# A change to a kernel

A Trainium2 kernel in Tile. Each change is traced through the code before it is run; then its result is given, and at the end why.

## The inputs

From the reference program:

~~~python
D_MODEL = 1024
BATCH = 1
SEQ = 256
DEPTH = 1
N_MEM = 256
NORM_EPS = 1e-6
NEG_INF = -1e30
MIX_WIDTH = D_MODEL
MOBA_WIDTH = MIX_WIDTH // 2
RET_WIDTH = MIX_WIDTH - MOBA_WIDTH
MOBA_HEAD_DIM = 64
MOBA_HEADS = MOBA_WIDTH // MOBA_HEAD_DIM
MOBA_BLOCK = 256
MOBA_TOPK = 3
MOBA_Q_BLOCK = 32
ROPE_THETA = 500000.0
ROPE_DIM = MOBA_HEAD_DIM // 4
RET_HEADS = 4
RET_V_DIM = RET_WIDTH // RET_HEADS
RET_QK_DIM = RET_V_DIM // 2
RET_CHUNK = 128
RET_THETA = 10000.0
CROSS_HEADS = 4
CROSS_HEAD_DIM = D_MODEL // CROSS_HEADS
D_FF = -(-8 * D_MODEL // (3 * 256)) * 256
W_MQ = MOBA_WIDTH
W_MK = MOBA_WIDTH
W_MV = MOBA_WIDTH
W_RQ = RET_HEADS * RET_QK_DIM
W_RK = RET_HEADS * RET_QK_DIM
W_RV = RET_WIDTH
W_RG = RET_WIDTH
IN_PROJ_WIDTH = W_MQ + W_MK + W_MV + W_RQ + W_RK + W_RV + W_RG
kernel_name = "hymba_moba_retnet_sandwich_layer"
_drawn_inputs = setup_inputs
def setup_inputs(seed: int = 0) -> dict:
    key = jax.random.key(seed)
    ks = jax.random.split(key, 16)
    def w(k, shape, fan_in):
        return jax.random.normal(k, shape, jnp.float32) * (fan_in ** -0.5)
    def gain(k):
        return 1.0 + 0.05 * jax.random.normal(k, (DEPTH, D_MODEL), jnp.float32)
    return {
        "x": jax.random.normal(ks[0], (BATCH, SEQ, D_MODEL), jnp.float32),
        "mem": jax.random.normal(ks[1], (BATCH, N_MEM, D_MODEL), jnp.float32),
        "g_pre_mix": gain(ks[2]),
        "w_in": w(ks[3], (DEPTH, D_MODEL, IN_PROJ_WIDTH), D_MODEL),
        "w_out": w(ks[4], (DEPTH, MIX_WIDTH, D_MODEL), MIX_WIDTH),
        "g_post_mix": gain(ks[5]),
        "g_pre_cross": gain(ks[6]),
        "g_mem": gain(ks[7]),
        "w_cq": w(ks[8], (DEPTH, D_MODEL, D_MODEL), D_MODEL),
        "w_ckv": w(ks[9], (DEPTH, D_MODEL, 2 * D_MODEL), D_MODEL),
        "w_co": w(ks[10], (DEPTH, D_MODEL, D_MODEL), D_MODEL),
        "g_post_cross": gain(ks[11]),
        "g_pre_ffn": gain(ks[12]),
        "w_gate_up": w(ks[13], (DEPTH, D_MODEL, 2 * D_FF), D_MODEL),
        "w_down": w(ks[14], (DEPTH, D_FF, D_MODEL), D_FF),
        "g_post_ffn": gain(ks[15]),
    }
def setup_inputs(seed=0):
    import zlib
    import numpy as np
    out = dict(_drawn_inputs(seed))
    spreads = {}
    factors = {}
    for name, (base, spread) in spreads.items():
        noise = np.random.default_rng([zlib.crc32(name.encode()), seed]).standard_normal(out[name].shape)
        drawn = base * np.exp(spread * noise) if base else spread * noise
        out[name] = __import__('jax').numpy.asarray(drawn.astype(out[name].dtype))
    for name, factor in factors.items():
        out[name] = (out[name] * factor).astype(out[name].dtype)
    return out
~~~

## The kernel

This version passes the check below. Parts that the changes do not touch are left out, as marked.

~~~python
from contextlib import ExitStack
import concourse.bass as bass
import concourse.tile as tile
from concourse import mybir
from concourse._compat import with_exitstack
F32 = mybir.dt.float32
F32R = mybir.dt.float32r
BF16 = mybir.dt.bfloat16
AF = mybir.ActivationFunctionType
ALU = mybir.AluOpType
AX = mybir.AxisListType
P = 128
D = 1024
EPS = 1e-6
MOBA_HEADS = 8
RET_HEADS = 4
CROSS_HEADS = 4
RING = 9
RAW = 6
FFN_Q = 64
HOMES = {1: ('kT', 'ret', 'qv', '21'), 2: ('qv', 'kT', 'ret', '21'), 3: ('qv', 'kT', 'ret', '21'), 4: ('kT', 'qv', 'ret', '12')}
SEVEN = tuple(HOMES)
ON_CHIP = (3, 4, 2, 1)
HOME_LOADS = "late-pool"
USE = 'r20 r21 d0 1:1 d1 1:2 1:5 d2 1:6 1:3 d3 1:7 d20 1:4 2:1 d21 2:2 d4 2:5 2:6 2:3 2:7 d5 2:4 3:1 3:2 d7 d9 d6 d8 3:5 3:6 3:3 3:7 d10 3:4 d11 d12 d13 d14 4:1 4:5 4:2 4:6 4:3 4:7 d15 4:4'.split()
SPLIT = 'r20 r21 d0 1:1 1:2 d1 1:5 d2 1:3 1:6 d3 1:7 1:4 d20 2:1 2:2 d4 d21 2:5 2:3 2:6 2:4 2:7 d5 3:2 3:1 d7 d6 d9 d8 3:5 3:3 3:6 3:4 3:7 d10 d12 d11 d14 d13 4:1 4:2 4:5 4:6 4:3 d15 4:7 4:4'.split()
DOWN_END = (16, 17, 18, 19)
FIRST_OUT = (0, 512, 768, 1024)
LAST_OUT = (0, 768, 1024)
ROW_TILES = tuple(int(what[1:]) for what in USE if what[0] == "r")
ROWS_AT = FFN_Q + 8
SEVEN_AT = ROWS_AT + 2 * len(ROW_TILES)
DOWN_AT = SEVEN_AT + 8 * len(SEVEN)
WAIT = {
    "cpb0": 2, "cpb1": 1, "cpv0": 7, "cpv1": 1, "cu0": 3, "cu1": 4, "ex_c0": 2, "ex_c1": 1, "ex_m00": 0,
    "ex_m10": 0, "ex_m11": 5, "f0_0": 8, "f0_1": 5, "g_add": 1, "g_silu": 5, "gate0": 3, "gate1": 6,
    "gp1": 5, "gp2": 0, "k_add": 0, "k_hl": 3, "lag": 2, "ret": 9, "low": 6, "mq": 0, "mb": 0, "mrow": 4, "ms": 21, "mst": 5,
    "nm_c0": 6, "nm_c1": 7, "nm_m00": 5, "nm_m10": 5, "nm_m11": 5, "pace": 58, "pv1": 2, "q_hl": 1, "ro0": 7,
    "ro1": 8, "rope_k0": 4, "rope_k1": 10, "rope_q0": 5, "rope_q1": 8, "rope_r0": 4, "rope_r1": 9, "rs": 0,
    "sc_c0": 0, "sc_c1": 0, "u0": 4, "u1": 3, "u2": 2, "u_add": 4, "u_mul": 4, "u_hl": 4, "xa_cross0": 0, "xa_cross1": 1,
    "xa_mix0": 8, "xa_mix1": 4, "near": 18, "now": 5, "sum": 3, "ts": 2, "ts0": 1, "ts1": 3, "s_silu": 4, "s_t0": 4, "s_mul": 1, "s_t1": 1, "xd": 4, "xh_cross0": 1, "xh_cross1": 1, "xh_mix0": 2, "xh_mix1": 2, "xn0": 2, "xn1": 2, "hold0": 1, "hold": 2, "hold_low": 3,
    "xs": 11, "fg0": 4, "fg1": 0, "xw_cross0": 4, "xw_cross1": 3, "xw_mix0": 4, "xw_mix1": 0,
}
WARM = 9
EARLY = 4
C_ID, C_MASK, C_MCOS, C_MSIN, C_RCOS, C_RSIN, C_DEC, C_END = 0, 128, 384, 416, 448, 576, 704, 1728
@with_exitstack
def tile_hybrid_layer(
    ctx: ExitStack,
    tc: tile.TileContext,
    gx: bass.AP,
    memT: bass.AP,
    x: bass.AP,
    mem: bass.AP,
    gpost: bass.AP,
    consts: bass.AP,
    weights: bass.AP,
    out: bass.AP,
):
    nc = tc.nc
    ctx.enter_context(tc.manual_schedule())
    cpool = ctx.enter_context(tc.tile_pool(name="cpool", bufs=1))
    hlp = ctx.enter_context(tc.tile_pool(name="hlp", bufs=RING))
    rawp = ctx.enter_context(tc.tile_pool(name="rawp", bufs=RAW))
    stp = ctx.enter_context(tc.tile_pool(name="stp", bufs=1))
    t2k = ctx.enter_context(tc.tile_pool(name="t2k", bufs=7))
    p4 = ctx.enter_context(tc.tile_pool(name="p4", bufs=2))
    pt4 = ctx.enter_context(tc.tile_pool(name="pt4", bufs=3))
    actp = ctx.enter_context(tc.tile_pool(name="actp", bufs=1))
    sm = ctx.enter_context(tc.tile_pool(name="sm", bufs=12))
    psS = ctx.enter_context(tc.tile_pool(name="psS", bufs=1, space=bass.MemoryType.PSUM))
    psB = ctx.enter_context(tc.tile_pool(name="psB", bufs=3, space=bass.MemoryType.PSUM))
    psC = ctx.enter_context(tc.tile_pool(name="psC", bufs=1, space=bass.MemoryType.PSUM))
    def tok(t):
        return slice(t * P, (t + 1) * P)
    def tmp2k(name):
        return t2k.tile([P, 512], F32, tag="t2k", name=name)
    def small(name):
        return sm.tile([P, 8], F32, tag="sm", name=name)
    turn = [0]
    def accS(name, slot=None):
        if slot is None:
            slot = turn[0]
            turn[0] = (slot + 1) % 4
        return psS.tile([P, 512], F32, tag=f"S{slot}", name=name)
    def accB(name):
        return psB.tile([P, 512], F32, tag="B", name=name)
    def accC(name):
        return psC.tile([P, 4, P], F32, tag="C", name=name)
    cst = cpool.tile([P, C_DEC], F32, tag="cst", name="cst")
    xg = cpool.tile([P, 288], F32, tag="xg", name="xg")
    gp = xg[:, 0:32].rearrange("p (g k) -> p g k", g=4)
    x_sb = cpool.tile([P, 2, D], F32, tag="x", name="x_sb")
    junk = cpool.tile([P, D], BF16, tag="junk", name="junk")
    mhalf = cpool.tile([P, 8], F32, tag="mhalf", name="mhalf")
    ident = cst[:, C_ID:C_ID + P]
    mcos = cst[:, C_MCOS:C_MCOS + 32].rearrange("p (t d) -> p t d", t=2)
    msin = cst[:, C_MSIN:C_MSIN + 32].rearrange("p (t d) -> p t d", t=2)
    rcos = cst[:, C_RCOS:C_RCOS + 128].rearrange("p (t d) -> p t d", t=2)
    rsin = cst[:, C_RSIN:C_RSIN + 128].rearrange("p (t d) -> p t d", t=2)
    T = {}
    rstd = {}
    emitted = set()
    def need(*keys):
        missing = [k for k in keys if k not in emitted]
        assert not missing, missing
    def st_tile(name, tag):
        T[f"{name}_k"] = stp.tile([P, 8, 512], F32R, tag=tag, name=name)
        T[name] = T[f"{name}_k"].rearrange("p k (s m) -> p s k m", s=2)
    raws, hls = {}, {}
    items = [("w", q) for q in range(FFN_Q)]
    queue = []
    sums = {}
    def load_home(engine, g, home, part, w):
        if part == 0:
            sums[(g, home)] = actp.tile([P, 2, D], F32, tag=home, name=f"sum_{home}{g}")
        engine.dma_start(sums[(g, home)][:, part, :], weights[w])
    def load_weight():
        if not queue:
            return
        q = queue.pop(0)
        kind, w = items[q][:2]
        if kind == "w":
            raws[q] = rawp.tile([P, D], F32, tag="raw", name=f"raw{q}")
            nc.sync.dma_start(raws[q], weights[w])
        else:
            for key in firsts[q]:
                if key[:2] not in follows:
                    load_home(nc.sync, *key)
            load_weight()
    homes = {}
    ringed = []
    split_at = {}
    ret_kept = [1000, 1000]
    beside = {}
    firsts, follows, released = {}, {}, {}
    def free_home(q, i):
        if len(ringed) < RING or last_use[ringed[-RING]] + WAIT["lag"] <= i:
            return "hl"
        if q >= FFN_Q and ("oT", 7, 1) in emitted:
            for tag in ("qv", "kT", "ret") if q < FFN_Q + 8 else ("ret",) if not ret_kept[0] - WAIT["ret"] < q <= ret_kept[1] else ():
                if tag not in homes or last_use[homes[tag]] + WAIT["lag"] <= i:
                    return tag
        return None
    def split_weight(q, parts=1, home="hl"):
        kind = items[q][0]
        if kind == "w":
            raw = raws.pop(q)
        else:
            g, tag, part = items[q][2:5]
            raw = sums[(g, tag)][:, part, :]
        if home == "hl":
            ringed.append(q)
            h = hlp.tile([P, 2, D], F32R, tag="hl", name=f"hl{q}")
        else:
            homes[home] = q
            h = actp.tile([P, 2, D], F32R, tag=home, name=f"hl{q}")
        w = D // parts
        for i in range(parts):
            n = slice(i * w, (i + 1) * w)
            nc.scalar.activation(h[:, 0, n], raw[:, n], AF.Copy)
            nc.vector.tensor_tensor(out=h[:, 1, n], in0=raw[:, n], in1=h[:, 0, n].bitcast(F32), op=ALU.subtract)
        hls[q] = h
        split_at[q] = step_no[0]
        if kind != "w":
            plus, more = items[q][5:7]
            if plus is not None:
                nc.vector.tensor_tensor(out=raw, in0=raw, in1=sums[(g, plus)][:, part, :], op=ALU.add)
            if more is not None:
                nc.gpsimd.dma_start(raw, weights[more], accum_op=ALU.add)
            for key in released.get(q, ()):
                load_home(nc.gpsimd if HOME_LOADS == "late-pool" else nc.sync, *key)
        if kind == "w":
            load_weight()
    def inv_rms(key, ss0, ss1=None, n=1):
        v = small(f"v_{key}")
        if ss1 is None:
            nc.vector.tensor_scalar(v[:, :n], ss0, EPS, None, op0=ALU.add)
        else:
            nc.vector.tensor_scalar(v[:, :n], ss0, ss1, EPS, op0=ALU.add, op1=ALU.add)
        r = cpool.tile([P, 8], F32, tag=f"r_{key}", name=f"r_{key}")
        nc.gpsimd.tensor_tensor(out=r[:, :n], in0=v[:, :n], in1=mhalf[:, :n], op=ALU.pow)
        rstd[key] = r
        return r
    def mean_square(dst, src, n):
        nc.scalar.activation(junk[:, :n], src, AF.Square, scale=1.0 / 32.0, accum_out=dst)
    def gain_split(name, g, src, k):
        dst, cols = T[name], slice(0, 256)
        emitted.update(((name, k, 0), (name, k, 1)))
        nc.scalar.activation(dst[:, 0, k, cols], src, AF.Copy, scale=gp[:, g, k:k + 1])
        nc.vector.scalar_tensor_tensor(dst[:, 1, k, cols], src, gp[:, g, k:k + 1], dst[:, 0, k, cols].bitcast(F32),
                                       op0=ALU.mult, op1=ALU.subtract)
    def split4(name, k0, t, c, n=4):
        dst = T[name][:, 0] if name == "fT" else T[name]
        nc.scalar.activation(dst[:, 0, k0:k0 + n, tok(t)], c[:, :n, :], AF.Copy)
        nc.vector.tensor_tensor(out=dst[:, 1, k0:k0 + n, tok(t)], in0=c[:, :n, :],
                                in1=dst[:, 0, k0:k0 + n, tok(t)].bitcast(F32), op=ALU.subtract)
        emitted.update((name, k, t) for k in range(k0, k0 + n))
    def evac(dst, acc, r):
        nc.scalar.activation(dst, acc, AF.Copy, scale=r)
    def row_rms(key):
        T[f"R_{key}"] = cpool.tile([P, 256], F32, tag="R", name=f"R_{key}")
        c = accC(f"c_R_{key}")
        for t in range(2):
            nc.tensor.transpose(c[:, t, :], rstd[f"{key}{t}"][:, 0:1].to_broadcast([P, P]), ident)
        nc.scalar.activation(T[f"R_{key}"], c[:, 0:2, :].rearrange("p t k -> p (t k)"), AF.Copy)
    active = []
    step_no = [0]
    resumed = [0]
    def spawn(gen, wait=0):
        active.append([step_no[0] + wait, gen])
    def run_side():
        for item in list(active):
            while item[0] <= step_no[0]:
                resumed[0] += 1
                try:
                    item[0] = step_no[0] + next(item[1])
                except StopIteration:
                    active.remove(item)
                    break
    def moba_qk(kind, t, acc):
        nat = tmp2k(f"nat_{kind}{t}")
        evac(nat, acc, rstd[f"x{t}"][:, 0:1])
# ... lines 224 to 240 left out
    def softmax_unit(key, n, keys, scale, fill, row=None, finish=None, after=None):
# ... lines 242 to 248 left out
        p = p4.tile([P, D], F32, tag="p4", name=f"p_{key}")
# ... lines 250 to 269 left out
        if finish is None:
            pt = pt4.tile([P, 8, P], F32, tag="pt4", name=f"ptT_{key}")
# ... lines 272 to 283 left out
    def masked_banks(t, g):
        keys = P * (t + 1)
        mask = cst[:, C_MASK + 256 - keys:C_MASK + 256]
        T[f"s_m{t}{g}"] = [accS(f"s_m{t}{g}{e}", e) for e in range(2)]
        wide = mask[:, None, :].to_broadcast([P, 512 // keys, keys])
        one, two = [s.rearrange("p (h k) -> p h k", k=keys) for s in T[f"s_m{t}{g}"]]
        nc.scalar.activation(one, wide, AF.Copy)
        nc.vector.tensor_copy(two, wide)
        yield 0
    def moba_unit(t, g, after=None):
# ... lines 294 to 310 left out
    def moba_units():
        yield from moba_unit(0, 0, masked_banks(1, 0))
        yield WAIT["u1"]
        yield from moba_unit(1, 0, masked_banks(1, 1))
        yield WAIT["u2"]
        yield from moba_unit(1, 1)
# ... lines 317 to 389 left out
        on = tmp2k(f"on{t}")
# ... lines 391 to 395 left out
    def ret_gate(t, acc):
        sg = tmp2k(f"rsg{t}")
        nc.scalar.activation(sg, acc, AF.Silu, scale=rstd[f"x{t}"][:, 0:1])
        on = T[f"ron{t}"]
        nc.vector.tensor_tensor(out=on, in0=on, in1=sg, op=ALU.mult)
        yield WAIT[f"gate{t}"]
        c = accC(f"c_ro{t}")
        for j in range(4):
            nc.tensor.transpose(c[:, j, :], on[:, j * P:(j + 1) * P], ident)
        split4("mixT", 4, t, c)
    posts = {}
    def load_gpost(i, wait=0):
        if wait:
            yield wait
        g = cpool.tile([P, D], F32, tag="gpost", name=f"gpost{i}")
        nc.sync.dma_start(g, gpost[i:i + 1, :].to_broadcast([P, D]))
        T["gpost"] = g
        yield 0
    def post_half(stage, t, half, acc):
        key = f"{stage}{t}"
        if key not in posts:
            posts[key] = (small(f"ss_{key}"), [None, None])
        ss, cg = posts[key]
        mean_square(ss[:, half:half + 1], acc, 512)
        cg[half] = tmp2k(f"cg_{key}{half}")
        nc.vector.tensor_tensor(out=cg[half], in0=acc, in1=T["gpost"][:, half * 512:(half + 1) * 512], op=ALU.mult)
    def post_add(stage, t):
        ss, cg = posts.pop(f"{stage}{t}")
        r = inv_rms(f"p_{stage}{t}", ss[:, 0:1], ss[:, 1:2])
        for half in range(2):
            xs = x_sb[:, t, half * 512:(half + 1) * 512]
            nc.vector.scalar_tensor_tensor(xs, cg[half], r[:, 0:1], xs, op0=ALU.mult, op1=ALU.add)
    def post_and_pre(stage, t, g, dst_name, key):
# ... lines 429 to 434 left out
        dst = T[dst_name]
        src = x_sb[:, t, :]
        if stage == "cross":
            src = p4.tile([P, D], F32, tag="p4", name=f"xn{t}")
# ... lines 439 to 455 left out
        if stage == "cross" and t == 1 and SEVEN:
            spawn(token_sums(), WAIT["ts"])
    def tri(dst, a, b, start, stop):
        nc.tensor.matmul(dst, a[0], b[0], start=start, stop=False, skip_group_check=True)
        nc.tensor.matmul(dst, a[0], b[1], start=False, stop=False, skip_group_check=True)
        nc.tensor.matmul(dst, a[1], b[0], start=False, stop=stop, skip_group_check=True)
    def hi_lo(hi, lo, src):
        nc.scalar.activation(hi, src, AF.Copy)
        nc.vector.tensor_tensor(out=lo, in0=src, in1=hi.bitcast(F32), op=ALU.subtract)
    def half_tiles(name):
        return [pt4.tile([P, 4, 256], F32R, tag="pt4", name=f"{name}{i}") for i in range(2)]
    def cross_unit(t):
        def fill(s):
            qh, ql, kh, kl = T["cqh"], T["cql"], T["ckh"], T["ckl"]
            for h in range(4):
                for kk in range(2):
                    k = 2 * h + kk
                    tri(s[h // 2][:, (h % 2) * 256:(h % 2 + 1) * 256],
                        (qh[:, k, tok(t)], ql[k // 4][:, k % 4, tok(t)]), (kh[:, k, :], kl[:, k, :]), kk == 0, kk == 1)
                if h == 1:
                    yield WAIT[f"sc_c{t}"]
            emitted.add(f"cs{t}")
        def finish(b, src):
            if "pth" not in T:
                need("cs0", "cs1")
                T["pth"] = actp.tile([P, 8, 256], F32R, tag="ret", name="pth")
                T["ptl"] = half_tiles("ptl")
            hi_lo(T["pth"][:, 4 * b:4 * b + 4, tok(t)], T["ptl"][b][:, :, tok(t)], src)
            emitted.add(f"pc{t}{b}")
        return softmax_unit(f"c{t}", 4, 256, 0.0625, fill, rstd[f"x1{t}"], finish)
    def cross_pv(hp):
        need(f"pc0{hp}", f"pc1{hp}")
        for pair in range(2):
            a = accS(f"co{hp}{pair}").rearrange("p (j q) -> p j q", j=2)
            k0 = 4 * hp + 2 * pair
            h = k0 // 2
            for i in range(2):
                n = slice((k0 + i) * P, (k0 + i + 1) * P)
                for mb in range(2):
                    tri(a[:, i, :], (T["cvh"][:, mb, n], T["cvl"][:, mb, n]),
                        (T["pth"][:, 2 * h + mb, :], T["ptl"][hp][:, 2 * pair + mb, :]), mb == 0, mb == 1)
            hi_lo(T["oT"][:, 0, k0:k0 + 2, :], T["oT"][:, 1, k0:k0 + 2, :], a)
            emitted.update(("oT", k0 + i, t) for i in range(2) for t in range(2))
            if pair == 0:
                yield WAIT[f"cpb{hp}"]
    def ffn_up(t, acc):
        f = tmp2k(f"f0_{t}")
        nc.vector.tensor_tensor(out=f, in0=acc, in1=T[f"sg0_{t}"], op=ALU.mult)
        yield WAIT[f"f0_{t}"]
        c = accC(f"c_f0_{t}")
        for i in range(4):
            nc.tensor.transpose(c[:, i, :], f[:, i * P:(i + 1) * P], ident)
        split4("fT", 0, t, c)
    def ffn_gate(t, acc):
        sg = tmp2k(f"sg0_{t}")
        nc.scalar.activation(sg, acc, AF.Silu)
        T[f"sg0_{t}"] = sg
        yield 0
    def ffn_gate_T(i, acc):
        buf = tmp2k(f"sg{i}")
        T[f"sg{i}"] = buf
        sg = buf[:, 0:256]
        nc.scalar.activation(sg, acc[:, 256:512], AF.Copy)
        yield WAIT["g_add"]
        nc.vector.tensor_tensor(out=sg, in0=acc[:, 0:256], in1=sg, op=ALU.add)
        yield WAIT["g_silu"]
        nc.scalar.activation(sg, sg, AF.Silu)
        emitted.add(f"sg{i}")
    def ffn_up_T(i, acc):
        buf = T.pop(f"sg{i}")
        f = buf[:, 256:512]
        nc.scalar.activation(f, acc[:, 256:512], AF.Copy)
        yield WAIT["u_add"]
        nc.vector.tensor_tensor(out=f, in0=acc[:, 0:256], in1=f, op=ALU.add)
        yield WAIT["u_mul"]
        need(f"sg{i}")
        nc.vector.tensor_tensor(out=f, in0=f, in1=buf[:, 0:256], op=ALU.mult)
        yield WAIT["u_hl"]
        if i == 20:
            T["f5"] = p4.tile([P, 2, 2, 256], F32R, tag="p4", name="f5")
        dst = T["f5"] if i >= 20 else T["fT"][:, (i // 4) % 2]
        hi_lo(dst[:, 0, i % 4, :], dst[:, 1, i % 4, :], f)
        emitted.update(("fT", i, t) for t in range(2))
        if i < 20:
            emitted.difference_update(("fT", i - 8, t) for t in range(2))
    def token_sums():
        T["comb"] = [(pt4 if i < 3 else p4).tile([P, 2, 4, P], F32R, tag="pt4" if i < 3 else "p4", name=f"comb{i}")
# ... lines 543 to 548 left out
            nc.vector.tensor_tensor(out=pair, in0=T["x2T"][:, 0, ks, :].bitcast(F32), in1=T["x2T"][:, 1, ks, :].bitcast(F32),
                                    op=ALU.add)
# ... lines 551 to 560 left out
    def token_operand(m, i):
        plain_k = {1: (2 * i, 0), 2: (2 * i + 1, 0), 4: (2 * i + 1, 1)}
        if m in plain_k:
            k, t = plain_k[m]
            return T["x2T"][:, 0, k, tok(t)], T["x2T"][:, 1, k, tok(t)]
        need(f"comb{i}")
        c = {7: 0, 5: 1, 6: 2, 3: 3}[m]
        return T["comb"][i][:, 0, c, :], T["comb"][i][:, 1, c, :]
    def f_store(g, t, f):
        c = accC(f"c_f{g}_{t}")
        for i in range(4):
            nc.tensor.transpose(c[:, i, :], f[:, i * P:(i + 1) * P], ident)
        dst = T["fT"][:, g % 2]
        nc.scalar.activation(dst[:, 0, :, tok(t)], c, AF.Copy)
        nc.vector.tensor_tensor(out=dst[:, 1, :, tok(t)], in0=c, in1=dst[:, 0, :, tok(t)].bitcast(F32), op=ALU.subtract)
        emitted.update(("fT", 4 * g + i, t) for i in range(4))
        emitted.difference_update(("fT", 4 * g - 8 + i, t) for i in range(4))
# ... lines 578 to 605 left out
    def final(t, n):
        nc.sync.dma_start(out[tok(t), n], x_sb[:, t, n])
# ... lines 608 to 630 left out
    def out_done(c, t, acc):
        post_half("mix", t, c, acc)
        if c == 1:
            spawn(post_and_pre("mix", t, 1, "x1T", "x1"))
            if t == 1:
                spawn(load_gpost(1, WAIT["gp1"]))
    def k_done(i, acc):
        kf = tmp2k(f"kf{i}")[:, 0:256]
        nc.scalar.activation(kf, acc[:, 256:512], AF.Copy)
        yield WAIT["k_add"]
        nc.vector.tensor_tensor(out=kf, in0=acc[:, 0:256], in1=kf, op=ALU.add)
        nc.vector.tensor_tensor(out=kf, in0=kf, in1=T["R_mem"], op=ALU.mult)
        yield WAIT["k_hl"]
        hi_lo(T["ckh"][:, i, :], T["ckl"][:, i, :], kf)
    def cq_done(i, acc):
        qf = tmp2k(f"qf{i}")[:, 0:256]
        nc.scalar.activation(qf, acc[:, 256:512], AF.Copy)
        yield WAIT["k_add"]
        nc.vector.tensor_tensor(out=qf, in0=acc[:, 0:256], in1=qf, op=ALU.add)
        yield WAIT["k_hl"] if i < 7 else WAIT["q_hl"]
        hi_lo(T["cqh"][:, i, :], T["cql"][i // 4][:, i % 4, :], qf)
        emitted.add(f"cq{i}")
        if i == 7:
            need(*[f"cq{k}" for k in range(8)])
            for t in range(2):
                spawn(cross_unit(t), WAIT[f"cu{t}"])
    def v_done(c, t, acc):
        if "cvh" not in T:
            need("cs0", "cs1")
            T["cvh"] = actp.tile([P, 2, D], F32R, tag="kT", name="cvh")
            T["cvl"] = actp.tile([P, 2, D], F32R, tag="qv", name="cvl")
        n = slice(c * 512, (c + 1) * 512)
        r = rstd[f"mem{t}"][:, 0:1]
        evac(T["cvh"][:, t, n], acc, r)
        nc.vector.scalar_tensor_tensor(T["cvl"][:, t, n], acc, r, T["cvh"][:, t, n].bitcast(F32), op0=ALU.mult,
                                       op1=ALU.subtract)
        if t == 1:
            spawn(cross_pv(c), WAIT[f"cpv{c}"])
    def co_done(c, t, acc):
        post_half("cross", t, c, acc)
        if c == 1:
            spawn(post_and_pre("cross", t, 3, "x2T", "x2"))
            if t == 1:
                spawn(load_gpost(2, WAIT["gp2"]))
# ... lines 675 to 689 left out
    def last_done(a, b, src):
        if not ends:
            T["cg"] = p4.tile([P, D], F32, tag="p4", name="cg_ffn1")
# ... lines 693 to 708 left out
    nq = [0]
    def col_steps(order, tiles, done, st, skip=0):
        count, seen = {}, {}
        for c, _ in order:
            count[c] = count.get(c, 0) + 1
        base = nq[0]
        nq[0] += len(order)
        seqs = [(i, t) for ts in tiles for i in range(len(order)) for t in ts]
        for i, t in seqs:
            c, kp = order[i]
            s = seen.get((c, t), 0)
            seen[(c, t)] = s + 1
            if i < skip:
                continue
            steps.append(("col", base + i, t, st, kp, (c, t), s == 0, s + 1 == count[c], done))
    def row_steps(tiles, done, st):
        for i in tiles:
            for half in range(2):
                steps.append(("row", nq[0], half, st, i, done))
            nq[0] += 1
    def plain(chunks):
        return [(c, kp) for c in chunks for kp in range(4)]
    both = [(0, 1)]
    first_then = [(0,), (1,)]
    starts = {}
    def mark(name):
        starts[name] = len(steps)
    mark("in")
    early = [(c, kp) for kp in range(4) for c in (0, 1)]
    for q in range(EARLY):
        for c in range(2):
            steps.append(("first", q, c))
            if q == 0 and c == 0:
                steps.append(("none", 0))
    col_steps(early, both, in_done, "xT", EARLY)
    for c in range(2, 6):
        col_steps(plain([c]), both, in_done, "xT")
    mark("out")
    for c in range(2):
        col_steps([(c, kp) for kp in (2, 3, 0, 1)], both, out_done, "mixT")
    mark("k")
    row_steps(range(8), k_done, "memT")
    mark("cq")
    row_steps(range(8), cq_done, "x1T")
    mark("v")
    col_steps(plain([0, 1]), both, v_done, "memT")
    mark("co")
    col_steps([(0, 0), (0, 1), (1, 0), (1, 1), (0, 2), (0, 3), (1, 2), (1, 3)], first_then, co_done, "oT")
    mark("ffn")
    def gu_first(c, t, acc):
        if c == 0:
            spawn(ffn_gate(t, acc), WAIT[f"fg{t}"])
        else:
            spawn(ffn_up(t, acc))
    def gu_done(i, acc):
        return ffn_up_T(i - 100, acc) if i >= 100 else ffn_gate_T(i, acc)
    col_steps(plain([0, 1]), first_then, gu_first, "x2T")
    items += [("w", q) for q in range(FFN_Q, FFN_Q + 8)]
    def add(q_item):
        items.append(q_item)
        return len(items) - 1
    def seven_items(g, w0):
        b = {"11": w0, "12": w0 + 2, "21": w0 + 4, "22": w0 + 6}
        one, two, three = HOMES[g][:3]
        held = HOMES[g][3] if three else None
        here = g in ON_CHIP
        plus = {1: three if held == "12" else None, 5: two if here else None, 6: three if held == "21" else None,
                3: three if held == "12" else None}
        more = {1: "12", 5: "22", 6: "21", 3: "12"}
        chain = {m: (kind, w, home, plus.get(m), None if plus.get(m) else more.get(m))
                 for m, kind, w, home in ((1, "first", "11", one), (3, "first", "22", two), (5, "sum", None, one),
                                          (6, "sum", None, one), (7, "sum", None, two), (4, "sum", None, one))}
        if held == "21":
            chain[2] = ("first", "21", three, None, None)
# ... lines 783 to 786 left out
        for m, (kind, source, home, plus, more) in chain.items():
# ... lines 788 to 791 left out
    def seven_step(g, m, part, q):
        acc = {1: "X", 6: "X", 7: "X", 4: "X", 2: "Z", 5: "Y", 3: "Y"}[m]
        begin = part == 0 and m in (1, 2, 5)
        steps.append(("seven", q, g, m, part, acc, begin))
# ... lines 796 to 805 left out
    for what in USE:
        if what[0] == "r":
            for up in range(2):
                for half in range(2):
                    steps.append(("row", place[what][up], half, "x2T", int(what[1:]) + 100 * up, gu_done))
        elif what[0] == "d":
            k = int(what[1:])
            for t in range(2):
                steps.append(("down", place[what], t, k // 4, k % 4, (0, 1)))
        else:
            for part in range(2):
                seven_step(int(what[0]), int(what[2]), part, place[what][part])
    blocks = [(place[f"d{k}"], k) for k in DOWN_END]
    for q, k in blocks:
        steps.append(("down", q, 0, k // 4, k % 4, (0, 1)))
    for half, piece in ((1, (0, 256)), (0, (0, 512)), (1, (256, 512))):
        for q, k in blocks:
            steps.append(("down", q, 1, k // 4, k % 4, (half,), piece))
    NQ = len(items)
    kept = [q for q, item in enumerate(items) if item[0] != "w" and "ret" in (item[3], item[5])]
    if kept:
        ret_kept[:] = kept[0], kept[-1]
    loads, last_read = {}, {}
    for q, item in enumerate(items):
        if item[0] == "w":
            continue
        kind, w, g, home, part, plus = item[:6]
        if kind == "first":
            firsts[q] = [(g, home, part, w)]
            if (g, home, part) in beside:
                firsts[q].append((g, beside[(g, home, part)][0], part, beside[(g, home, part)][1]))
            for key in firsts[q]:
                loads.setdefault(key[:2], []).append(key)
        for h in (home, plus):
            if h:
                last_read[(g, h)] = q
    if HOME_LOADS != "early":
        for home in ("kT", "qv", "ret"):
            users = [key for key in loads if key[1] == home]
            for a, b in zip(users, users[1:]):
                follows[b] = a
                released.setdefault(last_read[a], []).extend(sorted(loads[b], key=lambda k: k[2]))
    last_use, first_use = {}, {}
    for i, s in enumerate(steps):
        last_use[s[1]] = i
        first_use.setdefault(s[1], i)
    due = {NQ: len(steps)}
    for q in reversed(range(NQ)):
        due[q] = min(first_use[q], due[q + 1] - 1)
    after = {}
    for q, item in enumerate(items):
        if item[0] == "sum":
            after[q] = max(p for p in range(q) if items[p][0] != "w" and items[p][2:5] == item[2:5])
    nc.gpsimd.memset(mhalf, -0.5)
    raws[0] = rawp.tile([P, D], F32, tag="raw", name="raw0")
    nc.scalar.dma_start(raws[0][:, 0:512], weights[0, :, 0:512])
    xr = [p4.tile([P, 4, 256], F32, tag="p4", name=f"xr{i}") for i in range(2)]
    nc.scalar.dma_start(xr[0][:, 1, :], gx[:, 288:544])
    nc.scalar.preload_act_table(AF.Exp)
    warm = accC("warm").rearrange("p j k -> p (j k)")
    def one(n):
        return nc.const_aps.tensor(1.0, [P, n], BF16)
    for _ in range(WARM):
        nc.tensor.matmul(warm, one(P), one(512), start=True, stop=True)
    qv = actp.tile([P, 2048], F32, tag="qv", name="qv")
    T["qT"] = qv[:, 0:1024].rearrange("p (j m) -> p j m", j=4)
    T["mv"] = qv[:, 1024:2048].rearrange("p (t d) -> p t d", t=2)
    kr = actp.tile([P, 2048], F32, tag="kT", name="kr")
    T["kT"] = kr[:, 0:1024].rearrange("p (j m) -> p j m", j=4)
    T["rqT"] = kr[:, 1024:1536].rearrange("p (j m) -> p j m", j=2)
    T["rkT"] = kr[:, 1536:2048].rearrange("p (j m) -> p j m", j=2)
    rvd = actp.tile([P, 2048], F32, tag="ret", name="rvd")
    T["rv"] = rvd[:, 0:1024].rearrange("p (t d) -> p t d", t=2)
    T["decay"] = rvd[:, 1024:2048].rearrange("p (h i) -> p h i", h=RET_HEADS)
    st_tile("xT", "stA")
    st_tile("mixT", "stB")
    raws[1] = rawp.tile([P, D], F32, tag="raw", name="raw1")
    nc.sync.dma_start(xg, gx[:, 0:288])
    nc.sync.dma_start(raws[0][:, 512:1024], weights[0, :, 512:1024])
    nc.sync.dma_start(raws[1][:, 0:512], weights[1, :, 0:512])
    nc.sync.dma_start(raws[1][:, 512:1024], weights[1, :, 512:1024])
    nc.sync.dma_start(xr[0][:, 2:4, :], gx[:, 544:1056].rearrange("p (k m) -> p k m", k=2))
    queue[:] = [q for q in range(2, len(items)) if items[q][0] in ("w", "first")]
    load_weight()
    load_weight()
    nc.sync.dma_start(xr[1], gx[:, 1056:2080].rearrange("p (k m) -> p k m", k=4))
    load_weight()
    def x_split(*ks):
        for k in ks:
            gain_split("xT", 0, xr[k // 4][:, k % 4, :], k)
    def mem_stats():
        mn = []
        for t in range(2):
            m = pt4.tile([P, D], F32, tag="pt4", name=f"memn{t}")
            nc.sync.dma_start(m, mem[tok(t), :])
            mn.append(m)
        nc.sync.dma_start(rvd[:, 1024:2048], consts[:, C_DEC:])
        spawn(load_gpost(0))
        yield WAIT["mst"]
        for t in range(2):
            ss = small(f"ss_mem{t}")
            mean_square(ss[:, 0:1], mn[t], D)
            inv_rms(f"mem{t}", ss[:, 0:1])
        yield WAIT["mrow"]
        row_rms("mem")
    def x_load():
        for t in range(2):
            nc.sync.dma_start(x_sb[:, t, :], x[tok(t), :])
        nc.sync.dma_start(cst[:, :C_DEC], consts[:, :C_DEC])
        yield 0
    def x_stats():
        for t in range(2):
            ss = small(f"ss_x{t}")
            mean_square(ss[:, 0:1], x_sb[:, t, :], D)
            inv_rms(f"x{t}", ss[:, 0:1])
        yield 0
    def mem_split():
        mr = [p4.tile([P, 4, 256], F32, tag="p4", name=f"mr{i}") for i in range(2)]
        for i in range(2):
            nc.sync.dma_start(mr[i], memT[:, 4 * i:4 * i + 4, :])
        yield 4
        st_tile("memT", "stA")
        for k in range(8):
            gain_split("memT", 2, mr[k // 4][:, k % 4, :], k)
            yield 1
    raw = raws.pop(0)
    hls[0] = hlp.tile([P, 2, D], F32R, tag="hl", name="hl0")
    ringed.append(0)
# ... lines 934 to 948 left out
    accs, downs = {}, {}
    for i, s in enumerate(steps):
# ... lines 951 to 953 left out
        if i == starts["k"]:
            st_tile("x1T", "stB")
            T["ckh"] = actp.tile([P, 8, 256], F32R, tag="kT", name="ckh")
            T["ckl"] = actp.tile([P, 8, 256], F32R, tag="qv", name="ckl")
        if i == starts["cq"]:
            T["cqh"] = actp.tile([P, 8, 256], F32R, tag="ret", name="cqh")
# ... lines 960 to 963 left out
            st_tile("x2T", "stA")
        if i == starts["ffn"]:
            f = stp.tile([P, 2, 2, 4, 256], F32R, tag="stB", name="fT")
# ... lines 967 to 976 left out
                    nc.tensor.matmul(accs[(c, t)], T["xT"][:, hx, q, tok(t)], h[:, hw, :], start=begin, stop=False)
        elif s[0] == "col":
            _, q, t, st, kp, key, first, last, done = s
            if first:
                accs[key] = accC(f"acc{i}").rearrange("p j k -> p (j k)") if st == "memT" and key == (1, 0) else accB(f"acc{i}")
            acc = accs[key]
            h = hls[q].rearrange("p s (k n) -> p s k n", k=2)
            for kk in range(2):
                k = 2 * kp + kk
                need((st, k, t))
                xh = T[st][:, 0, k, tok(t)]
                xl = T[st][:, 1, k, tok(t)]
                nc.tensor.matmul(acc, xh, h[:, 0, kk, :], start=(first and kk == 0), stop=False)
                nc.tensor.matmul(acc, xh, h[:, 1, kk, :], start=False, stop=False)
                nc.tensor.matmul(acc, xl, h[:, 0, kk, :], start=False, stop=(last and kk == 1))
            if last:
                del accs[key]
                done(key[0], t, acc)
        elif s[0] == "row":
            _, q, half, st, nt, done = s
            if half == 0:
                accs["row"] = accB(f"acc{i}")
            acc = accs["row"]
            if half == 0:
                need(*[(st, k, t) for k in range(8) for t in range(2)])
            wide, narrow = (range(6), ()) if half == 0 else (range(6, 8), range(8))
            if q % 2:
                wide, narrow = (range(2), range(8)) if half == 0 else (range(2, 8), ())
            ops = [(k, 1) for k in wide] + [(k, 0) for k in narrow]
            if q % 2 and half == 0:
                ops = ops[2:] + ops[:2]
            for k, w in ops:
                begin = half == 0 and (k, w) == ops[0]
                end = half == 1 and (k, w) == ops[-1]
                if w:
                    nc.tensor.matmul(acc, hls[q][:, 0, k * P:(k + 1) * P], T[f"{st}_k"][:, k, :], start=begin, stop=end,
                                     skip_group_check=True)
                else:
                    nc.tensor.matmul(acc[:, 0:256], hls[q][:, 1, k * P:(k + 1) * P], T[st][:, 0, k, :], start=begin,
                                     stop=end, skip_group_check=True)
            if half == 1:
# ... lines 1018 to 1041 left out
        elif s[0] == "seven":
# ... lines 1043 to 1047 left out
            for kk in range(2):
                xh, xl = token_operand(m, 2 * part + kk)
                end = part == 1 and kk == 1
                for n, (a, w) in enumerate(((xh, 0), (xh, 1), (xl, 0))):
                    nc.tensor.matmul(acc, a, h[:, w, kk, :], start=begin and kk == 0 and n == 0, stop=end and n == 2,
                                     skip_group_check=True)
            if part == 1:
                spawn(seven_done(g, m, accs[(g, name)]))
        if i in opening:
            opening[i]()
        if i in late:
            spawn(late[i]())
        run_side()
        quiet = resumed[0] == 0
        resumed[0] = 0
        if pending_split:
            q = pending_split[0]
            paced = q <= 2 + WAIT["pace"] * 0.01 * i
            home = free_home(q, i)
            hold = 0 <= i - starts["ffn"] + WAIT["hold0"] < WAIT["hold"] and q - s[1] > WAIT["hold_low"]
            if q >= FFN_Q + 8:
                paced = q not in after or split_at[after[q]] + WAIT["sum"] <= i
                near = due[q] - i <= (WAIT["near"] if i - split_at[q - 1] >= 2 else WAIT["now"])
            else:
                near = q - s[1] <= WAIT["low"]
            if paced and home and not hold and (quiet or near):
                split_weight(pending_split.pop(0), 2 if q < 4 else 1, home)
    step_no[0] += 1000
    run_side()
    assert not active and not pending_split
def _layout(inputs):
    import numpy as np
    a = {k: np.asarray(v) for k, v in inputs.items()}
    def cols(w, c0, order, n=512):
        return [w[kp * 256:(kp + 1) * 256, c0:c0 + n].reshape(2, P, n).transpose(1, 0, 2).reshape(P, 2 * n)
                for kp in order]
    k4 = range(4)
    blocks = []
    w_in, w_out = a["w_in"][0], a["w_out"][0]
    blocks += [w_in[k * P:(k + 1) * P, 0:D] for k in k4]
# ... lines 1088 to 1094 left out
    def rows(w, i):
        return [w[:, i * P:(i + 1) * P].reshape(8, P, P).transpose(1, 0, 2).reshape(P, D)]
    w_cq, w_ckv, w_co = a["w_cq"][0], a["w_ckv"][0], a["w_co"][0]
    for w in (w_ckv, w_cq):
        for i in range(8):
            blocks += rows(w, i)
    for c in (2, 3):
        blocks += cols(w_ckv, c * 512, k4)
    for half in range(2):
        for c in range(2):
            blocks += cols(w_co, c * 512, (2 * half, 2 * half + 1))
    gu, dn = a["w_gate_up"][0], a["w_down"][0]
    ff = dn.shape[0]
    def gate_up(tiles):
        return [b for i in tiles for b in rows(gu, i) + rows(gu, ff // P + i)]
    def quarter(k_half, c0):
        ks = [2 * i + k_half for i in range(4)]
        return [np.concatenate([gu[k * P:(k + 1) * P, c0:c0 + 512] for k in ks[2 * b:2 * b + 2]], axis=1) for b in range(2)]
    def seven(j):
        return [b for k_half in range(2) for c0 in (512 * j, ff + 512 * j) for b in quarter(k_half, c0)]
    blocks += cols(gu, 0, k4) + cols(gu, ff, k4) + gate_up(ROW_TILES)
    for j in SEVEN:
        blocks += seven(j)
    blocks += [dn[k * P:(k + 1) * P] for k in range(ff // P)]
    weights = np.stack(blocks)
    def tiles_T(v):
        return np.ascontiguousarray(v[0].T.reshape(8, P, 256).transpose(1, 0, 2))
# ... lines 1122 to 1145 left out
    return {
        "gx": np.concatenate([gpre.reshape(P, 32), tiles_T(a["x"]).reshape(P, 2048)], axis=1),
        "memT": tiles_T(a["mem"]),
        "x": np.ascontiguousarray(a["x"][0]),
        "mem": np.ascontiguousarray(a["mem"][0]),
        "gpost": gpost,
        "consts": c,
        "weights": weights,
    }
def kernel(**inputs):
    import concourse.bacc as _bacc
    import concourse.tile as _tile
    from concourse import mybir as _mybir
    from concourse.bass_utils import run_bass_kernel_spmd as _run
    nc = _bacc.Bacc("TRN2", target_bir_lowering=False, num_devices=1)
    arrays, args = {}, []
    for name, v in _layout(inputs).items():
        arrays[f"in_{name}_dram"] = v
        args.append(nc.dram_tensor(f"in_{name}_dram", v.shape, _mybir.dt.from_np(v.dtype), kind="ExternalInput").ap())
    args.append(nc.dram_tensor("out_0_dram", (256, D), _mybir.dt.float32, kind="ExternalOutput").ap())
    with _tile.TileContext(nc) as tc:
# ... lines 1167 to 1170 left out
~~~

## The check

Each version is built for the chip and then run in the instruction-level simulator with its race detector on. The run must end, and the outputs must be finite and agree with the reference within bounds. A version can fail by a data race, a semaphore race, a deadlock, NaN or inf, wrong values, a read of memory that it has not written, or a refusal by the build. The simulator fills memory that was never written with NaN and refuses most reads of bytes that still belong to an earlier tile. Tile gives a tile its slot at its first write; tiles of one tag take their slots in the order in which the code first writes them, while other ready work may be reordered; a deadlock over slots is found when the kernel is built.

## Change 1, to the kernel above

~~~diff
--- before.py
+++ after.py
@@ -18,17 +18,19 @@
 RING = 9
 RAW = 6
 FFN_Q = 64
-HOMES = {1: ('kT', 'ret', 'qv', '21'), 2: ('qv', 'kT', 'ret', '21'), 3: ('qv', 'kT', 'ret', '21'), 4: ('kT', 'qv', 'ret', '12')}
+HOMES = {0: ('hA', 'kT', None, None), 1: ('hB', 'qv', None, None), 2: ('hA', 'kT', 'ret', '21'),
+         3: ('hB', 'qv', None, None), 4: ('hA', 'kT', 'ret', '12')}
 SEVEN = tuple(HOMES)
-ON_CHIP = (3, 4, 2, 1)
+ON_CHIP = (3, 4, 2, 1, 0)
+DMA_LOW = ()
 HOME_LOADS = "late-pool"
-USE = 'r20 r21 d0 1:1 d1 1:2 1:5 d2 1:6 1:3 d3 1:7 d20 1:4 2:1 d21 2:2 d4 2:5 2:6 2:3 2:7 d5 2:4 3:1 3:2 d7 d9 d6 d8 3:5 3:6 3:3 3:7 d10 3:4 d11 d12 d13 d14 4:1 4:5 4:2 4:6 4:3 4:7 d15 4:4'.split()
-SPLIT = 'r20 r21 d0 1:1 1:2 d1 1:5 d2 1:3 1:6 d3 1:7 1:4 d20 2:1 2:2 d4 d21 2:5 2:3 2:6 2:4 2:7 d5 3:2 3:1 d7 d6 d9 d8 3:5 3:3 3:6 3:4 3:7 d10 d12 d11 d14 d13 4:1 4:2 4:5 4:6 4:3 d15 4:7 4:4'.split()
+USE = '0:1 0:2 1:1 1:2 r20 r21 0:5 0:6 0:3 0:7 0:4 1:5 d20 1:6 1:3 d21 1:7 d0 1:4 d1 2:1 d2 2:2 2:5 d3 2:6 2:3 d4 2:7 2:4 d5 3:1 d6 3:2 d7 3:5 d8 3:6 3:3 d9 3:7 d10 3:4 d11 4:1 d12 4:5 d13 4:2 4:6 d14 4:3 4:7 d15 4:4'.split()
+SPLIT = '0:1 0:2 1:1 1:2 r20 0:5 r21 0:3 0:6 0:7 0:4 1:5 d20 1:3 1:6 d21 1:7 d0 1:4 d1 2:1 2:2 d2 2:5 2:3 d3 2:6 d4 2:7 d5 2:4 3:1 d6 3:2 d7 3:5 d8 3:3 3:6 d9 3:7 d10 3:4 d11 4:1 d12 4:2 4:5 d13 4:3 4:6 d14 4:7 d15 4:4'.split()
 DOWN_END = (16, 17, 18, 19)
 FIRST_OUT = (0, 512, 768, 1024)
 LAST_OUT = (0, 768, 1024)
 ROW_TILES = tuple(int(what[1:]) for what in USE if what[0] == "r")
-ROWS_AT = FFN_Q + 8
+ROWS_AT = FFN_Q
 SEVEN_AT = ROWS_AT + 2 * len(ROW_TILES)
 DOWN_AT = SEVEN_AT + 8 * len(SEVEN)
 WAIT = {
@@ -38,7 +40,7 @@
     "nm_c0": 6, "nm_c1": 7, "nm_m00": 5, "nm_m10": 5, "nm_m11": 5, "pace": 58, "pv1": 2, "q_hl": 1, "ro0": 7,
     "ro1": 8, "rope_k0": 4, "rope_k1": 10, "rope_q0": 5, "rope_q1": 8, "rope_r0": 4, "rope_r1": 9, "rs": 0,
     "sc_c0": 0, "sc_c1": 0, "u0": 4, "u1": 3, "u2": 2, "u_add": 4, "u_mul": 4, "u_hl": 4, "xa_cross0": 0, "xa_cross1": 1,
-    "xa_mix0": 8, "xa_mix1": 4, "near": 18, "now": 5, "sum": 3, "ts": 2, "ts0": 1, "ts1": 3, "s_silu": 4, "s_t0": 4, "s_mul": 1, "s_t1": 1, "xd": 4, "xh_cross0": 1, "xh_cross1": 1, "xh_mix0": 2, "xh_mix1": 2, "xn0": 2, "xn1": 2, "hold0": 1, "hold": 2, "hold_low": 3,
+    "xa_mix0": 8, "xa_mix1": 4, "near": 18, "now": 5, "sum": 3, "ts": 0, "ts0": 1, "ts1": 0, "s_silu": 4, "s_t0": 4, "s_mul": 1, "s_t1": 1, "xd": 4, "xh_cross0": 1, "xh_cross1": 1, "xh_mix0": 2, "xh_mix1": 2, "xn0": 2, "xn1": 2, "hold0": 1, "hold": 2, "hold_low": 3,
     "xs": 11, "fg0": 4, "fg1": 0, "xw_cross0": 4, "xw_cross1": 3, "xw_mix0": 4, "xw_mix1": 0,
 }
 WARM = 9
@@ -88,8 +90,9 @@
     def accC(name):
         return psC.tile([P, 4, P], F32, tag="C", name=name)
     cst = cpool.tile([P, C_DEC], F32, tag="cst", name="cst")
-    xg = cpool.tile([P, 288], F32, tag="xg", name="xg")
-    gp = xg[:, 0:32].rearrange("p (g k) -> p g k", g=4)
+    gains = cpool.tile([P, 32], F32, tag="gains", name="gains")
+    xg = t2k.tile([P, 512], F32, tag="t2k", name="xg")
+    gp = gains.rearrange("p (g k) -> p g k", g=4)
     x_sb = cpool.tile([P, 2, D], F32, tag="x", name="x_sb")
     junk = cpool.tile([P, D], BF16, tag="junk", name="junk")
     mhalf = cpool.tile([P, 8], F32, tag="mhalf", name="mhalf")
@@ -131,19 +134,21 @@
     homes = {}
     ringed = []
     split_at = {}
-    ret_kept = [1000, 1000]
+    keep = {}
     beside = {}
     firsts, follows, released = {}, {}, {}
     def free_home(q, i):
         if len(ringed) < RING or last_use[ringed[-RING]] + WAIT["lag"] <= i:
             return "hl"
         if q >= FFN_Q and ("oT", 7, 1) in emitted:
-            for tag in ("qv", "kT", "ret") if q < FFN_Q + 8 else ("ret",) if not ret_kept[0] - WAIT["ret"] < q <= ret_kept[1] else ():
-                if tag not in homes or last_use[homes[tag]] + WAIT["lag"] <= i:
+            for tag in ("qv", "kT", "ret", "hA", "hB"):
+                if not keep[tag][0] - WAIT["ret"] < q <= keep[tag][1] and (tag not in homes or
+                                                                           last_use[homes[tag]] + WAIT["lag"] <= i):
                     return tag
         return None
     def split_weight(q, parts=1, home="hl"):
         kind = items[q][0]
+        dma_low = kind == "w" and items[q][1] - DOWN_AT in DMA_LOW
         if kind == "w":
             raw = raws.pop(q)
         else:
@@ -159,7 +164,11 @@
         for i in range(parts):
             n = slice(i * w, (i + 1) * w)
             nc.scalar.activation(h[:, 0, n], raw[:, n], AF.Copy)
-            nc.vector.tensor_tensor(out=h[:, 1, n], in0=raw[:, n], in1=h[:, 0, n].bitcast(F32), op=ALU.subtract)
+            if dma_low:
+                nc.scalar.activation(h[:, 1, n], h[:, 0, n].bitcast(F32), AF.Copy, scale=-1.0)
+                nc.gpsimd.dma_start(h[:, 1, n], weights[items[q][1]], accum_op=ALU.add)
+            else:
+                nc.vector.tensor_tensor(out=h[:, 1, n], in0=raw[:, n], in1=h[:, 0, n].bitcast(F32), op=ALU.subtract)
         hls[q] = h
         split_at[q] = step_no[0]
         if kind != "w":
@@ -186,10 +195,11 @@
         nc.scalar.activation(junk[:, :n], src, AF.Square, scale=1.0 / 32.0, accum_out=dst)
     def gain_split(name, g, src, k):
         dst, cols = T[name], slice(0, 256)
+        gain = (xg if name == "xT" else gains)[:, 8 * g + k:8 * g + k + 1]
         emitted.update(((name, k, 0), (name, k, 1)))
-        nc.scalar.activation(dst[:, 0, k, cols], src, AF.Copy, scale=gp[:, g, k:k + 1])
-        nc.vector.scalar_tensor_tensor(dst[:, 1, k, cols], src, gp[:, g, k:k + 1], dst[:, 0, k, cols].bitcast(F32),
-                                       op0=ALU.mult, op1=ALU.subtract)
+        nc.scalar.activation(dst[:, 0, k, cols], src, AF.Copy, scale=gain)
+        nc.vector.scalar_tensor_tensor(dst[:, 1, k, cols], src, gain, dst[:, 0, k, cols].bitcast(F32), op0=ALU.mult,
+                                       op1=ALU.subtract)
     def split4(name, k0, t, c, n=4):
         dst = T[name][:, 0] if name == "fT" else T[name]
         nc.scalar.activation(dst[:, 0, k0:k0 + n, tok(t)], c[:, :n, :], AF.Copy)
@@ -498,19 +508,6 @@
             emitted.update(("oT", k0 + i, t) for i in range(2) for t in range(2))
             if pair == 0:
                 yield WAIT[f"cpb{hp}"]
-    def ffn_up(t, acc):
-        f = tmp2k(f"f0_{t}")
-        nc.vector.tensor_tensor(out=f, in0=acc, in1=T[f"sg0_{t}"], op=ALU.mult)
-        yield WAIT[f"f0_{t}"]
-        c = accC(f"c_f0_{t}")
-        for i in range(4):
-            nc.tensor.transpose(c[:, i, :], f[:, i * P:(i + 1) * P], ident)
-        split4("fT", 0, t, c)
-    def ffn_gate(t, acc):
-        sg = tmp2k(f"sg0_{t}")
-        nc.scalar.activation(sg, acc, AF.Silu)
-        T[f"sg0_{t}"] = sg
-        yield 0
     def ffn_gate_T(i, acc):
         buf = tmp2k(f"sg{i}")
         T[f"sg{i}"] = buf
@@ -755,15 +752,8 @@
     mark("co")
     col_steps([(0, 0), (0, 1), (1, 0), (1, 1), (0, 2), (0, 3), (1, 2), (1, 3)], first_then, co_done, "oT")
     mark("ffn")
-    def gu_first(c, t, acc):
-        if c == 0:
-            spawn(ffn_gate(t, acc), WAIT[f"fg{t}"])
-        else:
-            spawn(ffn_up(t, acc))
     def gu_done(i, acc):
         return ffn_up_T(i - 100, acc) if i >= 100 else ffn_gate_T(i, acc)
-    col_steps(plain([0, 1]), first_then, gu_first, "x2T")
-    items += [("w", q) for q in range(FFN_Q, FFN_Q + 8)]
     def add(q_item):
         items.append(q_item)
         return len(items) - 1
@@ -822,9 +812,9 @@
         for q, k in blocks:
             steps.append(("down", q, 1, k // 4, k % 4, (half,), piece))
     NQ = len(items)
-    kept = [q for q, item in enumerate(items) if item[0] != "w" and "ret" in (item[3], item[5])]
-    if kept:
-        ret_kept[:] = kept[0], kept[-1]
+    for tag in ("qv", "kT", "ret", "hA", "hB"):
+        kept = [q for q, item in enumerate(items) if item[0] != "w" and tag in (item[3], item[5])]
+        keep[tag] = (kept[0], kept[-1]) if kept else (1000, 1000)
     loads, last_read = {}, {}
     for q, item in enumerate(items):
         if item[0] == "w":
@@ -840,7 +830,7 @@
             if h:
                 last_read[(g, h)] = q
     if HOME_LOADS != "early":
-        for home in ("kT", "qv", "ret"):
+        for home in ("kT", "qv", "ret", "hA", "hB"):
             users = [key for key in loads if key[1] == home]
             for a, b in zip(users, users[1:]):
                 follows[b] = a
@@ -880,7 +870,7 @@
     st_tile("xT", "stA")
     st_tile("mixT", "stB")
     raws[1] = rawp.tile([P, D], F32, tag="raw", name="raw1")
-    nc.sync.dma_start(xg, gx[:, 0:288])
+    nc.sync.dma_start(xg[:, 0:288], gx[:, 0:288])
     nc.sync.dma_start(raws[0][:, 512:1024], weights[0, :, 512:1024])
     nc.sync.dma_start(raws[1][:, 0:512], weights[1, :, 0:512])
     nc.sync.dma_start(raws[1][:, 512:1024], weights[1, :, 512:1024])
@@ -914,6 +904,7 @@
         nc.sync.dma_start(cst[:, :C_DEC], consts[:, :C_DEC])
         yield 0
     def x_stats():
+        nc.vector.tensor_copy(gains, xg[:, 0:32])
         for t in range(2):
             ss = small(f"ss_x{t}")
             mean_square(ss[:, 0:1], x_sb[:, t, :], D)
@@ -995,7 +986,7 @@
         elif s[0] == "row":
             _, q, half, st, nt, done = s
             if half == 0:
-                accs["row"] = accB(f"acc{i}")
+                accs["row"] = (accS if st == "x2T" else accB)(f"acc{i}")
             acc = accs["row"]
             if half == 0:
                 need(*[(st, k, t) for k in range(8) for t in range(2)])
@@ -1065,7 +1056,7 @@
             paced = q <= 2 + WAIT["pace"] * 0.01 * i
             home = free_home(q, i)
             hold = 0 <= i - starts["ffn"] + WAIT["hold0"] < WAIT["hold"] and q - s[1] > WAIT["hold_low"]
-            if q >= FFN_Q + 8:
+            if q >= FFN_Q:
                 paced = q not in after or split_at[after[q]] + WAIT["sum"] <= i
                 near = due[q] - i <= (WAIT["near"] if i - split_at[q - 1] >= 2 else WAIT["now"])
             else:
@@ -1112,7 +1103,7 @@
         return [np.concatenate([gu[k * P:(k + 1) * P, c0:c0 + 512] for k in ks[2 * b:2 * b + 2]], axis=1) for b in range(2)]
     def seven(j):
         return [b for k_half in range(2) for c0 in (512 * j, ff + 512 * j) for b in quarter(k_half, c0)]
-    blocks += cols(gu, 0, k4) + cols(gu, ff, k4) + gate_up(ROW_TILES)
+    blocks += gate_up(ROW_TILES)
     for j in SEVEN:
         blocks += seven(j)
     blocks += [dn[k * P:(k + 1) * P] for k in range(ff // P)]
@@ -1157,7 +1148,7 @@
     import concourse.tile as _tile
     from concourse import mybir as _mybir
     from concourse.bass_utils import run_bass_kernel_spmd as _run
-    nc = _bacc.Bacc("TRN2", target_bir_lowering=False, num_devices=1)
+    nc = _bacc.Bacc("TRN2", target_bir_lowering=False, num_devices=1, dynamic_dma_scratch_size=2048)
     arrays, args = {}, []
     for name, v in _layout(inputs).items():
         arrays[f"in_{name}_dram"] = v
~~~

### Trace

1. The diff, in order.
- `HOMES` gains group 0 and tags `hA`, `hB`; `USE`/`SPLIT` are reordered; `ROWS_AT` falls from 72 to 64; `ts`, `ts1` become 0.
- `xg` moves from `cpool` to a `t2k` slot; new `gains` [128,32] in `cpool`; `gp` now views `gains`.
- `ret_kept` becomes `keep`, per tag; `free_home` offers five tags.
- `DMA_LOW = ()` with a branch in `split_weight`.
- `gain_split` picks `xg` or `gains`; `x_stats` copies `xg[:, 0:32]` to `gains`.
- `ffn_up`, `ffn_gate`, `gu_first`, their col steps and 8 items go.
- Follow/release covers five homes; x2T rows use `accS`; the split threshold is `FFN_Q`; `_layout` drops the two `cols(gu...)`; DMA scratch is set to 2048.

2. Layout indices. D_FF = 2816, so 22 tiles of 128. Groups 0..4 cover tiles 0..19 and r20, r21 the rest. `ROWS_AT` = 64, `SEVEN_AT` = 68, `DOWN_AT` = 68 + 40 = 108. `_layout` gives 64 blocks, 4 row blocks, 40 seven blocks, then 22 down blocks. The numbers agree.

3. `dma_low`: is the accumulate path live? The tuple is empty, so the condition is always False. The vector subtract runs as before.

4. `xg` and `gains`. `nc.sync.dma_start(xg[:, 0:288], gx[:, 0:288])` writes the 288 columns. `gain_split` for "xT" reads column 8*0+k of `xg`, which is written. For "memT" it reads `gains`, column 16+k; the writer is `nc.vector.tensor_copy(gains, xg[:, 0:32])` in `x_stats`. Could memT come first? The delay `xs` = 11 suggests not, but the table that spawns it is left out. `moba_qk` needs `rstd["x0"]`, which the same `x_stats` makes, so the copy sits ahead of the natural-layout `t2k` traffic. The copy is SBUF to SBUF fp32 on VectorE, which is legal. `xg`'s slot becomes free after it.

5. Space. The change adds 16384 (two [2,1024] fp32 homes) + 128 - 1152 (xg). Visible old sum: cst 2816, xg 1152, x 8192, junk 2048, mhalf 32, R 1024, gpost 4096, about 384 of `r_` tiles, hl 73728, raw 24576, stA and stB 32768, t2k 14336, p4 8192, pt4 12288, actp 24576, sm 384: 210592. The new sum is 225952. The Trainium skill's SBUF page gives 224 KiB active, less a 16 KiB descriptor carveout; with 2048 bytes reserved instead, 227328 remain. It fits with 1376 to spare, if the parameter is bytes per partition and hidden tiles stay small.

6. Descriptors in the smaller scratch. A Pool `dma_start(raw, weights[more], accum_op=ALU.add)` moves 128 rows of 4096 bytes: for a plain transfer to 128 partitions the Trainium skill's DMA page gives 9 read and 9 write descriptors per engine. That count is small; how the builder treats the smaller ring is not printed.

7. x2T readiness. Old col steps read t=0 for eight steps, then t=1, each under `need`. New steps 0:1 0:2 1:1 1:2 are eight steps on t=0 (`plain_k` gives (2i,0) and (2i+1,0)); r20 then needs both t at ffn+8. Part 0 of 0:1 reads k=0,2 and part 1 reads k=4,6, without a `need`. `co_done` for t=0 fires at ffn-9; the cross delays (4, 0, 2, 1) total 7, so k 0..7 would be out about ffn-2. The body of `post_and_pre` is left out. For t=1 the spawn is at ffn-1, plus 7 gives ffn+6, ahead of ffn+8.

8. fT generations. g=0 goes to half 0, read by d0..d3; `f_store` for g=2 follows 2:7/2:4, after d3. g=3 rewrites half 1; d7 stands before 3:5. g=4 rewrites half 0; d11 stands before 4:1. d20 comes 16 or more steps after r20's last half, beyond the 12 of `u_add` + `u_mul` + `u_hl`. `difference_update` with -8 for g=0 removes nothing.

9. PSUM banks. The seven accumulators X, Z, Y open at `m in (1, 2, 5)`. Order 0:1 0:2 1:1 1:2 opens X0, Z0, X1, Z1. If they come from `psB` with 3 slots, Z1 needs Z0's slot. Z0 is complete after 0:2 and is consumed by `seven_done`, so a slot comes back without X0 closing. Then Y0 follows Z1, and 1:5 follows 0:3, which ends Y0. Rows move to S, freeing B; the down sums open first at d20, after all rows. The allocation line is left out.

10. Homes: can a split tile take a tag after a prefetched sum has it? Items: 0:1 64-65, 0:2 66-67, 1:1 68-69, 1:2 70-71, r20 72-73, 0:5 74-75, r21 76-77, 0:3 78-79, d20 88, 1:3 89-90, d21 93, 2:2 102-103. A split appears to load five w's ahead. So split 71 allocates kT's sum, split 72 qv's, split 77 ret's. `keep` with `WAIT["ret"]` = 9 bars kT for q above 69, qv for q above 80, ret for q above 93. Hence qv for 73..80 and ret for 78..93 are allowed though already prefetched; choosing one would put the hl tile behind a sum that a later split reads, a cycle over slots.

11. Is it chosen? `hl` is tried first. With 65, 66, 67 in qv, kT, ret, the ring holds 64, 68, 69 and on. 77 needs 68 (last use ffn+4, free at ffn+6); by the `near`/`now` rule it is split near ffn+8. 78..80 need 69..71, free by ffn+9. So qv is not taken at that pace. 83 needs 74, used at ffn+16, free at ffn+18; its split falls near ffn+18 by the two-step rule, earlier if a quiet step comes. That is tight; it depends on yields in left-out bodies.

12. Do the new hA and hB loads wait on older tiles? Groups 0 and 1 are their first users, so no. Later users are in `released` and load after `last_read` of the earlier sum. Since `keep` bars q from 64-9 up to the last holder, no split tile lands between them. kT's first load waits only on cvh or an early split tile, whose readers need loads issued before it on the sync queue.

13. Forecast. No certain fault was met. The leading danger is a slot deadlock from step 10, possible and not shown; next are space and x2T timing. The riskiest new access is the `gains` read by memT, closed by the `tensor_copy` in `x_stats` as far as printed delays order it. A pass is somewhat more likely than not.

Verdict before the run: it passes the check (chance of passing: 60 in 100).

### Result

The version deadlocked.

~~~text
DeadlockException: Deadlock detected!
Tile raw112_2617 (needed by I-2618, InstDMACopy from kernel.py::128) is waiting for a slot of tag 'raw' of pool 'rawp' (bufs=6); all of that tag's slots are held by raw104_2362, raw109_2531, raw88_2218, raw93_2235, raw96_2247, raw99_2319.
Tile hl83_2468 (needed by I-2469, InstActivation from kernel.py::166) is waiting for a slot of tag 'ret' of pool 'actp' (bufs=1); all of that tag's slots are held by sum_ret2_2359.
Tile sum_kT2_2471 (needed by I-2472, InstDMACopy from kernel.py::120) is waiting for a slot of tag 'kT' of pool 'actp' (bufs=1); all of that tag's slots are held by sum_kT0_2215.
If the tiles on a line above must be live at the same time, raise bufs= for their tag or give some of them another tag.
  line 1157, in kernel: with _tile.TileContext(nc) as tc:
~~~

## Trying a fix

Step 10 found it. `hl83_2468` took `ret` behind prefetched `sum_ret2_2359`, whose readers are later splits. That unissued split of 83 still needs `sum_kT0_2215`, so `sum_kT2_2471` waits; `raw112_2617` waits behind unsplit raws. `free_home` must bar tags already prefetched, `qv` and `kT` too.

~~~diff
--- before.py
+++ after.py
@@ -143,6 +143,8 @@
         if q >= FFN_Q and ("oT", 7, 1) in emitted:
             for tag in ("qv", "kT", "ret", "hA", "hB"):
-                if not keep[tag][0] - WAIT["ret"] < q <= keep[tag][1] and (tag not in homes or
-                                                                           last_use[homes[tag]] + WAIT["lag"] <= i):
+                loaded = any(home == tag for _, home in sums)
+                if q <= keep[tag][1] and (loaded or q > keep[tag][0] - WAIT["ret"]):
+                    continue
+                if tag not in homes or last_use[homes[tag]] + WAIT["lag"] <= i:
                     return tag
         return None
~~~

Once a tag's first sum is loaded, no split tile enters it until its last sum is read. Item 83 now waits for the ring: 74 is last used at ffn+17, free at ffn+19, and 83 is first used at ffn+23. Items 84 to 93 also find ring slots before use. No space is added. A late split or a fault hidden behind the deadlock remains possible; a pass is likely. Chance of passing: 80 in 100.

The patched version passed the check.

The run confirms that barring tags present in `sums` removes the deadlock; the patched version was not run on a chip. It cures the fault for the check and gives up the loans of `ret` to 78..93 and `qv` to 73..77. `kT` was already barred above 65. "74 is last used at ffn+17, free at ffn+19" should read ffn+16 and ffn+18. No printed place needs the same mend.

## Why change 1 failed

Under `tc.manual_schedule()` each engine issues its instructions in the order written, and `ret` has one slot (bufs=1), so a borrower must not follow a sum whose readers come after it on the same engine. Item 83 passed the margin, since 102 - 9 = 93. Before the change `qv` and `kT` were lent only below item 72, and `ret` from item 72 on by the same margin of 9; that margin happened to suffice there.

On a chip. The build stops while the instructions are being ordered, so no program exists and nothing reaches a chip.

The trace in hindsight. Step 10 reached the mechanism: "ret for 78..93 are allowed though already prefetched". Step 11 then let it go: "That is tight". Its numbers for 74 are right, but it placed the split of 83 near ffn+18 and let only a quiet step bring it earlier.

83 is first used at ffn+23 and its `due` is ffn+22, because 91 is used at ffn+30 and each earlier item is due at least a step before the next. `near` is 18, so 83 can become eligible from ffn+4, once split 82 is two steps old. On the trace's own numbers 82 needs 73, free at ffn+13, so 83 can be tried at ffn+15. In that window `free_home` falls through to the homes, and in the failing version nothing there asks whether `sums` already occupies the tag. The patched version asks it.

Step 10's other two bars are off. `kept` also tests `item[5]`, the plus home, and groups 0 and 1 are in `ON_CHIP`. So kT starts at 74 (0:5), giving 65 rather than 69, and qv starts at 86 (1:5), giving 77 rather than 80. Step 11's placing of 66 in kT is therefore barred too, since 65 < 66.

To carry over. When a change lets split tiles borrow a tag that prefetched tiles also use, compute for each tag the item whose split issues the prefetch, and check that the guard bars every later item up to the last holder. A margin counted in items does not follow the prefetch distance.
